# A change to a kernel

A Trainium2 kernel in raw Bass. Each change is traced through the code before it is run; then its result is given, and at the end why.

## The inputs

From the reference program:

~~~python
D_MODEL = 1024
BATCH = 1
SEQ = 512
DEPTH = 2
CHUNK = 64
N_MIXERS = 2
N_CONV_LAYERS = (DEPTH + 1) // 2
N_SSD_LAYERS = DEPTH // 2
N_MOD = 6
EPS = 1e-6
SC_WIDTH = 3
M_EXPAND = 2
M_D_INNER = M_EXPAND * D_MODEL
M_HEAD_DIM = 64
M_N_HEADS = M_D_INNER // M_HEAD_DIM
M_N_GROUPS = 8
M_HEADS_PER_GROUP = M_N_HEADS // M_N_GROUPS
M_D_STATE = 128
M_CONV_WIDTH = 4
M_CONV_DIM = M_D_INNER + 2 * M_N_GROUPS * M_D_STATE
M_IN_DIM = M_D_INNER + M_CONV_DIM + M_N_HEADS
SSD_CHUNK = CHUNK
D_FF = -(-8 * D_MODEL // (3 * 256)) * 256
DEPTH_2 = 1
ATTN_HEAD_DIM = 64
ATTN_WIDTH = D_MODEL // 2
ATTN_HEADS = ATTN_WIDTH // ATTN_HEAD_DIM
LEFT_CHUNKS = 8
BAND = (LEFT_CHUNKS + 1) * CHUNK
REL_CLIP = 128
N_REL = 2 * REL_CLIP + 1
DN_HEAD_DIM = 128
DN_WIDTH = D_MODEL - ATTN_WIDTH
DN_HEADS = DN_WIDTH // DN_HEAD_DIM
CONV_WIDTH = 4
MIX_WIDTH = ATTN_WIDTH + DN_WIDTH
IN_PROJ_WIDTH = 3 * ATTN_WIDTH + 4 * DN_WIDTH + 2 * DN_HEADS
PEER_HEADS = 8
PEER_KEY_DIM = 256
N_KEYS = 128
def setup_inputs(seed=0):
    out = dict(first_inputs(seed))
    for name, value in second_inputs(seed + 1).items():
        if name != "x":
            out[name + "_2"] = value
    return out
def setup_inputs(seed=0):
    import zlib
    import numpy as np
    out = dict(_drawn_inputs(seed))
    spreads = {}
    factors = {'m_conv_b': 5.794,
     'm_d': 3.007,
     'm_norm_g': 21.043,
     'norm1_gain_2': 8.0,
     'attn_q_gain_2': 8.0,
     'attn_k_gain_2': 8.0,
     'attn_out_gain_2': 64.0,
     'dn_a_log_2': 3.987,
     'dn_dt_bias_2': 3.005,
     'dn_out_gain_2': 22.99,
     'norm2_gain_2': 42.302,
     'peer_query_gain_2': 41.256,
     'attn_rel_bias_2': 5.626}
    for name, (base, spread) in spreads.items():
        noise = np.random.default_rng([zlib.crc32(name.encode()), seed]).standard_normal(out[name].shape)
        drawn = base * np.exp(spread * noise) if base else spread * noise
        out[name] = jnp.asarray(drawn.astype(out[name].dtype))
    for name, factor in factors.items():
        out[name] = (out[name] * factor).astype(out[name].dtype)
    return out
~~~

## The kernel

This version passes the check below. Parts that the changes do not touch are left out, as marked.

~~~python
from contextlib import ExitStack
import concourse.bass as bass
from concourse import mybir
ALU = mybir.AluOpType
ACT = mybir.ActivationFunctionType
F32 = mybir.dt.float32
F32R = mybir.dt.float32r
U32 = mybir.dt.uint32
AX_X = mybir.AxisListType.X
D = 1024
S = 512
FF = 2816
# ... lines 13 to 36 left out
    def tick(self, key):
        self.n += 1
        self.value[key] = self.n
        return self.sem, 1
    def at(self, key):
        return self.sem, self.value.get(key, 0)
# ... lines 43 to 48 left out
    def tick(self, key, slot=0):
        self.n[slot] += 16
        self.value[key] = (self.sems[slot], self.n[slot])
        return self.sems[slot], 16
    def at(self, key):
        return self.value.get(key, (self.sems[0], 0))
class Ring:
    def __init__(self, items, book):
        self.items, self.no, self.keys = items, {}, []
        book.append(self)
    def begin(self):
        self.keys = []
    def claim(self, key):
        self.no[key] = len(self.keys)
        self.keys.append(key)
        return self.items[self.no[key] % len(self.items)]
# ... lines 65 to 76 left out
    def claim(self, key, banks):
        i = self.turn.get(banks, 0)
        self.turn[banks] = i + 1
        b = banks[i % len(banks)]
        self.where[key] = (b, self.n[b])
        self.n[b] += 1
        return self.aps[b]
    def __getitem__(self, key):
        return self.aps[self.where.get(key, (0, 0))[0]]
    def vacant(self, key):
        b, n = self.where[key]
        return self.sems[b], n
    def release(self, key):
        return self.sems[self.where.get(key, (0, 0))[0]], 1
    def done(self, key):
        b, n = self.where.get(key, (0, -1))
        return self.sems[b], n + 1
class Unissued:
    def then_inc(self, sem, value):
        return self
class Engine:
    def __init__(self, e):
        self.e, self.known = e, {}
    def wait_ge(self, sem, value):
        if value > self.known.get(sem.name, 0):
            self.known[sem.name] = value
            if self.e is not None:
                self.e.wait_ge(sem, value)
    def mm(self, o, a, b, start=True, stop=True, skip=False):
        if self.e is None:
            return Unissued()
        return self.e.matmul(o, a, b, start=start, stop=stop, skip_group_check=skip)
# ... lines 109 to 112 left out
    def act(self, o, a, func, bias=0.0, scale=1.0, accum=None):
        if self.e is None:
            return Unissued()
        if accum is None:
            return self.e.activation(o, a, func, bias=bias, scale=scale)
        return self.e.activation(o, a, func, bias=bias, scale=scale, accum_out=accum)
    def tt(self, o, a, b, op):
        if self.e is None:
            return Unissued()
        return self.e.tensor_tensor(o, a, b, op)
    def ts(self, o, a, s1, op0, s2=None, op1=None):
        if self.e is None:
            return Unissued()
        if op1 is None:
            return self.e.tensor_scalar(o, a, s1, None, op0)
        return self.e.tensor_scalar(o, a, s1, s2, op0, op1)
    def stt(self, o, a, s, b, op0, op1):
        if self.e is None:
            return Unissued()
        return self.e.scalar_tensor_tensor(out=o, in0=a, scalar=s, in1=b, op0=op0, op1=op1)
# ... lines 133 to 142 left out
    def copy(self, o, a):
        return Unissued() if self.e is None else self.e.tensor_copy(o, a)
    def recip(self, o, a):
        return Unissued() if self.e is None else self.e.reciprocal(o, a)
    def red(self, o, a, op):
        return Unissued() if self.e is None else self.e.tensor_reduce(o, a, AX_X, op)
# ... lines 149 to 157 left out
def drive(*programs):
    live = list(programs)
    while live:
        live = [g for g in live if next(g, True) is None]
def build(nc, t, out):
    ctx = ExitStack()
    with ctx:
        book = []
        new_sem = lambda name: ctx.enter_context(nc.semaphore(name))
        signal = lambda name: Signal(new_sem(name), book)
# ... lines 168 to 170 left out
        psum = ctx.enter_context(nc.psum_tensor("psum", [128, 8, 512], F32))
# ... lines 172 to 176 left out
        at = [0]
# ... lines 178 to 220 left out
        ps = Psum([psum[:, i, :] for i in range(8)], [new_sem(f"bank{i}_free") for i in range(8)], book)
        ga = Psum(tmp[3:6], [new_sem(f"ga{i}_free") for i in range(3)], book)
# ... lines 223 to 498 left out
        at[0] = BASE
# ... lines 500 to 549 left out
        at[0] = BASE
# ... lines 551 to 587 left out
        at[0] = BASE
# ... lines 589 to 641 left out
            def done(ins):
                step[0] += 1
                ins.then_inc(*sig.tick((tag, "soft", step[0])))
                e.wait_ge(*sig.at((tag, "soft", step[0])))
# ... lines 646 to 755 left out
        def dve_ssd_a(e, n):
# ... lines 757 to 764 left out
            e.tt(quads(segb[p]), quads(ps[k2]), cstok[:, c, hs].unsqueeze(2).broadcast_to([128, 4, 128]),
                 ALU.subtract).then_inc(*s_seg.tick(n))
            e.tt(cbm[p], ps[k1][:, 0:128], tri, ALU.mult)
            e.wait_ge(*s_seg.at(n))
            e.ts(segb[p], segb[p], 0.0, ALU.min).then_inc(*s_min.tick(n))
# ... lines 770 to 777 left out
        def act_ssd_a(e, n):
# ... lines 779 to 789 left out
            e.act(btk[p], ps[k1][:, 128:256], ACT.Copy).then_inc(*ps.release(k1))
# ... lines 791 to 825 left out
        def dve_ssd_b(e, n):
# ... lines 827 to 832 left out
            if c == 3:
                e.wait_ge(*s_y.at(n))
                for u in range(2):
                    kk = 2 * g + u
                    e.stt(xs[:, kk, :], xs[:, kk, :], cc("md", kk), ps["sy", g, u], ALU.mult, ALU.add).then_inc(
                        *ps.release(("sy", g, u)))
            elif c:
# ... lines 840 to 844 left out
                e.tt(kept, ps["ss", g, c][:, 0:256], kept, ALU.add).then_inc(*ps.release(("ss", g, c)))
        def act_ssd_b(e, n):
            g, c = ITS[n]
            if c == 0:
                e.wait_ge(*s_st.at(n))
                e.act(st[g % 2], ps["ss", g, 0][:, 0:256], ACT.Copy).then_inc(*ps.release(("ss", g, 0)))
# ... lines 851 to 855 left out
        def act_norm_pair(e, g):
            for u in range(2):
                e.wait_ge(*ga.done(("z", 2 * g + u)))
                act_square(e, ("zn", g, u), xs[:, 2 * g + u, :])
            act_rstd(e, ("zn", g), rst[g % 2])
        def dve_norm_pair(e, g):
            dve_rstd(e, ("zn", g), ("zn", g, 1), 256, rst[g % 2])
            e.wait_ge(*rs_ok.at(("zn", g)))
            for u in range(2):
                kk = 2 * g + u
                e.stt(xs[:, kk, :], xs[:, kk, :], cc("mng", kk), rst[g % 2], ALU.mult, ALU.mult).then_inc(
# ... lines 867 to 875 left out
        def act_z(e, kk):
            act_ahead(e)
            b = ga.claim(("z", kk), (0, 1, 2))
            e.wait_ge(*ga.vacant(("z", kk)))
# ... lines 880 to 883 left out
        def dve_z(e, kk):
            dve_ahead(e)
            e.wait_ge(*ps.done(("z", kk)))
            e.tt(xs[:, kk, :], xs[:, kk, :], ga["z", kk], ALU.mult).then_inc(*ga.release(("z", kk)))
# ... lines 888 to 923 left out
        at[0] = hi_at
        o_f, o_r = [tiles(a, 16) for a in take_r(8192)]
        ol_r = tiles(take_r(8192, xs_at)[1], 16)
        def act_o(e):
            for kk in range(16):
                e.wait_ge(*n_ok.at(kk))
                e.act(o_r[:, kk, :], xs[:, kk, :], ACT.Copy).then_inc(*o_hi.tick(kk))
        def dve_o(e):
            for kk in range(16):
                e.wait_ge(*o_hi.at(kk))
                e.tt(ol_r[:, kk, :], xs[:, kk, :], o_f[:, kk, :], ALU.subtract).then_inc(*o_lo.tick(kk))
        orhs = lambda k: (o_r[:, k, :], ol_r[:, k, :])
        half_of = lambda f: slice(256 * f, 256 * f + 256)
        part = [slice(128 * j, 128 * j + 128) for j in range(4)]
        pairs = lambda a: a.rearrange("p (k n) -> p k n", k=2)
        merge = lambda a: a.rearrange("p k n -> p (k n)")
        v4 = lambda a: a.rearrange("p (h n) -> p h n", h=4)
        bc = lambda a: a.unsqueeze(2).broadcast_to([128, 4, 128])
        each = lambda a: a.unsqueeze(1).broadcast_to([128, 4, 128])
        tail = view("tail", LOW, WORDS - LOW, F32)
        t_at = [0]
        def room(n):
            a = t_at[0]
            t_at[0] += n
            assert t_at[0] <= WORDS - LOW, t_at[0]
# ... lines 949 to 958 left out
        keys = tiles(room(256), 2)
        iota, qrs = room(16), room(32)
        vals = tiles(room(256), 16)
        vidx = tiles(room(256).bitcast(U32), 16)
        vif = tiles(room(256), 16)
        tv = tiles(room(128), 8)
        tpos = tiles(room(128).bitcast(U32), 8)
        tab = room(128).bitcast(U32)
        taf, ea = room(128), room(128)
        sm8 = room(16)
        gates = [room(128) for _ in range(2)]
        eidx = [room(128).bitcast(U32) for _ in range(2)]
        dots = [room(GG) for _ in range(8)]
        halo = tiles(room(36), 12)
        pair_of = lambda a: a.rearrange("p (c h) -> p c h", c=2)
        btok, gtok, eg, eb, wk, gl = [pair_of(room(8)) for _ in range(6)]
# ... lines 975 to 981 stand in the diff
        PT = [tiles(over[:, 7680 + 512 * i:8192 + 512 * i], 4) for i in range(2)]
        Q, K, V, Z = [tiles(over[:, 1024 * i:1024 * i + 1024], 4) for i in range(4)]
        SB = [over[:, 2048:4096], over[:, 0:2048]]
        nine = lambda a: [a[:, 512 * i:512 * i + 512] for i in range(9)]
        kv_mem = tail[:, 3584:7680]
        spare_set = [kv_mem[:, 512 * i:512 * i + 512] for i in range(8)] + [merge(H[:, 4:6, :])]
        first_set = [m[:, 512 * i:512 * i + 512] for m in ring_mem[0:3] for i in range(4)][0:9]
        SETS = [nine(over[:, 4096:8704]), first_set, nine(over[:, 4096:8704]), spare_set]
# ... lines 990 to 995 left out
        HB, AVB, ATB, QGB, SCB, QSB = (2, 3, 4, 5, 6, 7), (2,), (3, 4), (4, 5, 6), (2, 3), (7,)
        PJB = ((0, 1, 5, 6, 7), (5, 6, 7))
        rel_in, lvl_in, key_in = landed("rel_landed"), landed("levels_landed"), landed("keys_landed", 2)
        t_h, q_ok, rel_ok, keys_ok = [
            signal(n) for n in ("h_tail", "qk_normed", "rel_masked", "keys_scaled")]
        s_ok, s_max, s_e, s_nrm, s_t, av_ok, aog_ok = [
            signal(n) for n in ("scores", "score_max", "probs", "probs_normed", "probs_turned", "att_values",
                                "att_normed")]
        ba_act, ba_dve, ba_pe = signal("ba_act"), signal("ba_dve"), signal("ba_pe")
        d_conv, d_silu, d_ok = signal("dn_conv"), signal("dn_silu"), signal("dn_normed")
# ... lines 1006 to 1012 stand in the diff
        def par(*programs):
            live = list(programs)
            while live:
                live = [g for g in live if next(g, True) is None]
                if live:
                    yield
        def wait_steps(n):
            for _ in range(n):
                yield
        def some(steps, n):
            for _ in range(n):
                next(steps, None)
# ... lines 1025 to 1048 left out
        def act_norm(e, i, f):
            for s in range(8):
                for m in ((0, 1), (2,), (3,))[s] if s < 3 else ():
# ... lines 1052 to 1054 left out
                    e.act(pairs(b), xT[:, 2 * m:2 * m + 2, half_of(f)], ACT.Square).then_inc(*sq_ok.tick(("tn", i, f, m)))
# ... lines 1056 to 1061 left out
        def dve_norm(e, i, f):
            for s in range(8):
                if s == 3:
                    dve_rstd(e, ("tn", i, f), ("tn", i, f, 3), D, rst[0][:, 0:256], 256)
                for k in range(4 * (s - 5), 4 * (s - 5) + 4) if s in (5, 6) else ():
# ... lines 1067 to 1071 left out
                    e.stt(hrows(k), xT[:, k, half_of(f)], pre(i, k), rst[0][:, 0:256], ALU.mult, ALU.mult).then_inc(
# ... lines 1073 to 1075 left out
        def pe_qkv(e, f):
            for s in range(15):
# ... lines 1078 to 1094 left out
                elif 8 <= n < 12:
# ... lines 1096 to 1101 left out
                    ins.then_inc(*ga.release(("v", f, n)))
                yield
        def act_qkv(e, f):
            for s in range(15):
                n = s - 1
                if 0 <= n < 12:
                    e.wait_ge(*gemm.at(pc["qkv", f, n]))
                    o = ps["qkv", f, n][:, 0:256]
                    if n < 8:
# ... lines 1111 to 1114 left out
                        e.act(sq[key][:, half_of(n % 2)], o, ACT.Square).then_inc(*sq_ok.tick(("rn", f, n)))
                        e.act(qk_at(n, f), o, ACT.Copy).then_inc(*ps.release(("qkv", f, n)))
                    else:
                        b = ga.claim(("v", f, n), (0, 1, 2))
                        e.wait_ge(*ga.vacant(("v", f, n)))
                        e.act(b[:, 0:256], o, ACT.Copy).then_inc(*ps.release(("qkv", f, n)))
                n = s - 3
                if 8 <= n < 12:
                    m = n - 8
                    e.wait_ge(*ga.done(("v", f, n)))
                    e.act(vtok[:, 2 * f:2 * f + 2, 128 * m:128 * m + 128], pairs(ps["vt", f, n][:, 0:256]),
                          ACT.Copy).then_inc(*ps.release(("vt", f, n)))
# ... lines 1127 to 1189 left out
        def act_att(e, f):
            for s in range(22):
                n = s - 4
                if 0 <= n < 16:
# ... lines 1194 to 1197 left out
                    e.act(PT[n % 2][:, 0:c + 1, :], ps["ap", f, n][:, 0:128 * c + 128].rearrange("p (j n) -> p j n", n=128),
                          ACT.Copy).then_inc(*ps.release(("ap", f, n)))
# ... lines 1200 to 1205 left out
                if n in (7, 15):
                    i = n // 8
                    e.wait_ge(*av_ok.at((f, n)))
                    e.act(qT[:, :, part[i]], v4(ps["av", f, i]), ACT.Copy).then_inc(*ps.release(("av", f, i)))
                yield
        def dve_att(e, f):
            mask_rel(e, f)
            for s in range(22):
                n = s - 2
                if 0 <= n < 16:
# ... lines 1216 to 1219 left out
                    e.ts(b[:, 0:L], b[:, 0:L], s4[:, 3:4], ALU.mult).then_inc(*s_nrm.tick((f, n, 1)))
                n = s - 1
                if 0 <= n < 16:
# ... lines 1223 to 1229 left out
                    if L > 256:
                        e.ts(b[:, 0:L - 256], ps["as", f, n][:, 0:L - 256], 0.125, ALU.mult, T[:, h, 0:1],
                             ALU.add).then_inc(*s_max.tick((f, n, 2)))
                    e.stt(b[:, L - near:L], ps["as", f, n][:, L - near:L], 0.125, T[:, h, 256 - near:256], ALU.mult,
                          ALU.add).then_inc(*ps.release(("as", f, n)))
# ... lines 1235 to 1237 left out
                    e.red(s4[:, 0:1], b[:, 0:L], ALU.max).then_inc(*s_max.tick((f, n, 0)))
                    e.wait_ge(*s_max.at((f, n, 0)))
                    e.ts(s4[:, 1:2], s4[:, 0:1], -1.0, ALU.mult).then_inc(*s_max.tick((f, n, 1)))
# ... lines 1241 to 1248 left out
        def act_aog(e, f):
            for m in range(2):
# ... lines 1251 to 1253 left out
                e.act(b, merge(qT[:, 2 * m:2 * m + 2, :]), ACT.Square).then_inc(*sq_ok.tick(("aog", f, m)))
# ... lines 1255 to 1257 left out
        def dve_aog(e, f):
# ... lines 1259 to 1262 left out
            for k in range(4):
                e.stt(qT[:, k, :], qT[:, k, :], cc("aog", k), rst[0][:, 0:256], ALU.mult, ALU.mult).then_inc(
# ... lines 1265 to 1302 left out
        def act_dnp(e, f):
            for s in range(18):
# ... lines 1305 to 1317 left out
                if s == 5:
                    e.wait_ge(*ba_pe.at((f, "turned")))
                    e.act(flat(btok), ps["bt", f][:, 0:8], ACT.Copy).then_inc(*ps.release(("bt", f)))
                    e.act(flat(gtok), ps["gt", f][:, 0:8], ACT.Copy).then_inc(*ps.release(("gt", f)))
# ... lines 1322 to 1327 left out
                if 0 <= d < 12:
                    key = "dn", f, d
                    b = ga.claim(key, (0, 1, 2))
                    e.wait_ge(*ga.vacant(key))
                    e.wait_ge(*gemm.at(pc[key]))
                    e.act(b[:, 0:256], ps[key][:, 0:256], ACT.Copy).then_inc(*ps.release(key))
                d = s - 3
                if 0 <= d < 12:
                    key = "dn", f, d
                    dst = dn_at(d)
                    e.wait_ge(*ga.done(key))
                    e.act(dst, dst, ACT.Silu).then_inc(*d_silu.tick((f, d)))
                    if d < 8:
# ... lines 1341 to 1345 left out
                        e.act(sq[k2][:, half_of(d % 2)], dst, ACT.Square).then_inc(*sq_ok.tick(("dnn", f, d)))
# ... lines 1347 to 1358 left out
        def dve_dnp(e, f):
            for s in range(18):
                if s == 2:
                    if f == 0:
                        e.wait_ge(*ba_act.at("nega"))
                        e.ts(d_nega[32:36, :], d_nega[32:36, :], -1.0, ALU.mult).then_inc(*ba_dve.tick("nega"))
                    softplus_dve(e, gT, soft, ba_act.at((f, "exp")), ba_dve, f)
                    e.ts(gT, gT, d_nega[32:36, 0:1], ALU.mult).then_inc(*ba_dve.tick((f, "g")))
# ... lines 1367 to 1370 left out
                if 0 <= d < 12:
                    key = "dn", f, d
                    b, y = ga[key], dn_at(d)
                    w = lambda tap: col[:, COL["dcw"] + 12 * tap + d:COL["dcw"] + 12 * tap + d + 1]
                    e.wait_ge(*ps.done(key))
# ... lines 1376 to 1382 stand in the diff
                        if f:
                            e.stt(y[:, 0:n], halo[:, d, 3 - n:3], w(tap), y[:, 0:n], ALU.mult, ALU.add).then_inc(
                                *d_conv.tick((key, tap, "edge")))
                        e.stt(y[:, n:256], b[:, 0:256 - n], w(tap), y[:, n:256], ALU.mult, ALU.add).then_inc(
                            *(d_conv.tick((key, tap)) if tap else ga.release(key)))
# ... lines 1388 to 1393 left out
                if s in (14, 15):
                    for g in (2 * (s - 14), 2 * (s - 14) + 1):
                        e.wait_ge(*rs_ok.at(("dnn", f, g)))
                        x = merge((Q, K)[g // 2][:, 2 * (g % 2):2 * (g % 2) + 2, :])
                        e.stt(x, x, 128.0 ** -0.5 if g < 2 else 1.0, R4[g], ALU.mult, ALU.mult).then_inc(
                            *d_ok.tick((f, g)))
                yield
        own = lambda c: (c // 2, part[c % 2], SETS[c])
# ... lines 1402 to 1404 left out
        def pe_invert(e, c):
            f, cs, (Lt, Xb, Db, dcy, DT, A_, Ktk, Vtk, GB) = own(c)
# ... lines 1407 to 1419 left out
            for h in range(4):
                ins = e.mm(o[:, part[h]], btok[:, j, h:h + 1].broadcast_to([128, 128]), ident)
# ... lines 1422 to 1493 left out
        def dve_invert(e, c):
# ... lines 1495 to 1499 left out
            e.tt(v4(dcy), each(gt_), bc(gtok[:, j, :]), ALU.mult).then_inc(*i_dve.tick((c, "gt")))
# ... lines 1501 to 1507 left out
            e.tt(v4(dcy), v4(dcy), each(tri), ALU.mult).then_inc(*i_dve.tick((c, "decay")))
# ... lines 1509 to 1517 left out
            e.tt(v4(Lt), v4(Lt), each(tris), ALU.mult).then_inc(*i_dve.tick((c, "L")))
# ... lines 1519 to 1522 left out
            e.tt(v4(Xb), v4(ps["lt", c]), each(lvl[:, 0, :]), ALU.mult).then_inc(*ps.release(("lt", c)))
            e.wait_ge(*ps.done(("lt", c)))
            e.tt(v4(Db), each(ident), v4(Xb), ALU.subtract).then_inc(*i_dve.tick((c, "D")))
            yield
            e.wait_ge(*i_pe.at((c, "xt")))
            e.stt(v4(DT), v4(ps["xt", c]), -1.0, each(ident), ALU.mult, ALU.add).then_inc(*ps.release(("xt", c)))
            yield
            for lev in range(1, 7):
                x, k1, k2 = ("x", c, lev), ("d", c, lev), ("dt", c, lev)
                e.wait_ge(*i_pe.at(x))
                e.tt(v4(Xb), v4(ps[x]), each(lvl[:, lev, :]), ALU.mult).then_inc(*ps.release(x))
# ... lines 1534 to 1536 left out
                if lev < 6:
                    e.wait_ge(*d_at(c, lev - 1))
                    e.tt(Db, Db, ps[k1], ALU.subtract).then_inc(*ps.release(k1))
                e.tt(DT, DT, ps[k2], ALU.subtract).then_inc(*ps.release(k2))
# ... lines 1541 to 1579 left out
        def act_advance(e, c):
# ... lines 1581 to 1585 left out
            e.act(Vn, ps["vn", c], ACT.Copy).then_inc(*ps.release(("vn", c)))
            yield
            e.wait_ge(*a_pe.at((c, "o")))
            e.act(mixd[:, :, cs], v4(ps["o", c]), ACT.Copy).then_inc(*ps.release(("o", c)))
            if c == 0:
                e.wait_ge(*a_pe.at((0, "kv")))
                e.act(Sst, ps["kv", 0], ACT.Copy).then_inc(*ps.release(("kv", 0)))
            yield
        def dve_advance(e, c):
            f, cs, (Lt, Xb, Db, dcy, DT, A_, Ktk, Vtk, GB) = own(c)
            j = c % 2
            if c:
# ... lines 1598 to 1602 left out
                e.tt(Rb, Vtk, Rb, ALU.subtract).then_inc(*a_dve.tick((c, "R")))
            yield
            yield
            if c in (1, 2):
# ... lines 1607 to 1611 left out
                e.tt(Sst, ps["kv", c], Sst, ALU.add).then_inc(*ps.release(("kv", c)))
# ... lines 1613 to 1630 left out
        def dve_post(e, f):
# ... lines 1632 to 1637 left out
            for g in range(2):
                e.wait_ge(*rs_ok.at(("dm", f, g)))
                y = merge(mixd[:, 2 * g:2 * g + 2, :])
                e.stt(y, y, cc("dog"), rst[g], ALU.mult, ALU.mult).then_inc(*mix_ok.tick((f, g, 0)))
            yield
            for g in range(2):
                y = merge(mixd[:, 2 * g:2 * g + 2, :])
                e.wait_ge(*mix_ok.at((f, g, 0)))
                e.wait_ge(*ps.done(("dz", f, 3)))
                e.tt(y, y, merge(Z[:, 2 * g:2 * g + 2, :]), ALU.mult).then_inc(*mix_ok.tick((f, g)))
# ... lines 1648 to 1659 left out
        def dve_wo(e, f):
            if f == 0:
                dve_derived_post(e, 4)
            for s in range(9):
                if s:
                    key = "wo", f, s - 1
                    x = xT[:, s - 1, half_of(f)]
# ... lines 1667 to 1669 left out
                    e.stt(x, ps[key][:, 0:256], post(4, s - 1), x, ALU.mult, ALU.add).then_inc(*ps.release(key))
                yield
        def pe_pq(e, f):
            for s in range(20):
                if s < 16:
                    key = "pq", f, s
                    o = ps.claim(key, QGB)
                    e.wait_ge(*ps.vacant(key))
# ... lines 1678 to 1691 stand in the diff
                        e.wait_ge(*ps.vacant(("qs", f)))
                    if n % 2:
                        b = sq["pq", f, n // 2]
                        e.wait_ge(*sq_ok.at(("pq", f, n)))
# ... lines 1696 to 1699 left out
                        ins.then_inc(*sq.release(("pq", f, n // 2)))
                yield
        def act_pq(e, f):
            for s in range(20):
                n = s - 1
                if 0 <= n < 16:
                    key = "pq", f, n
                    if n % 2 == 0:
                        sq.claim(("pq", f, n // 2), (0, 1, 2))
                        e.wait_ge(*sq.vacant(("pq", f, n // 2)))
                    b = sq["pq", f, n // 2]
                    e.wait_ge(*gemm.at(pc[key]))
                    e.act(b[:, half_of(n % 2)], ps[key][:, 0:256], ACT.Square).then_inc(*sq_ok.tick(key))
                    b = ga.claim(key, (0, 1, 2))
# ... lines 1714 to 1724 stand in the diff
                    e.act(q, q, ACT.Ln).then_inc(*ln_ok.tick(("qs", f)))
                    e.wait_ge(*ln_ok.at(("qs", f)))
                    e.act(q, q, ACT.Exp, scale=-0.5).then_inc(*q_rs.tick(f))
                yield
        def dve_pq(e, f):
            for s in range(20):
                if s == 0 and f == 0:
                    e.wait_ge(*key_in.at("keys"))
                    for u in range(2):
                        e.ts(keys[:, u, :], keys[:, u, :], cc("pqg", u), ALU.mult).then_inc(*keys_ok.tick(u))
                if s == 18:
                    e.wait_ge(*sq.done(("pq", f, 7)))
                    e.ts(qrs[:, 16 * f:16 * f + 16], ps["qs", f][:, 0:16], 1.0 / 256, ALU.mult, EPS,
                         ALU.add).then_inc(*ps.release(("qs", f)))
                yield
# ... lines 1740 to 1750 left out
        def act_tok(e, c):
            yield
            for u in range(2):
# ... lines 1754 to 1756 left out
                e.act(htk[c % 2][:, 512 * u:512 * u + 512], ps["htk", c, u], ACT.Copy).then_inc(*ps.release(("htk", c, u)))
                yield
        def dve_top16(e, c, name, a, s, v, x):
            e.vmax(v[:, 0:8], s).then_inc(*k_dve.tick((c, name, a, 0)))
            e.wait_ge(*k_dve.at((c, name, a, 0)))
            e.vindex(x[:, 0:8], v[:, 0:8], s).then_inc(*k_dve.tick((c, name, a, 1)))
            e.wait_ge(*k_dve.at((c, name, a, 1)))
            e.vdrop(s, v[:, 0:8], s).then_inc(*k_dve.tick((c, name, a, 2)))
            e.wait_ge(*k_dve.at((c, name, a, 2)))
            e.vmax(v[:, 8:16], s).then_inc(*k_dve.tick((c, name, a, 3)))
# ... lines 1767 to 1833 stand in the diff
            e.recip(sm8[:, 8:16], sm8[:, 0:8]).then_inc(*k_dve.tick((c, "gate_rec")))
# ... lines 1835 to 1840 stand in the diff
            yield from par(pe_att(e, f), both(wait_steps(16 * f), pe_dnp(e, f)))
            yield from par(pe_invert(e, 2 * f), pe_invert(e, 2 * f + 1), pe_aog(e, f))
            yield from pe_advance(e, 2 * f)
            yield from pe_advance(e, 2 * f + 1)
# ... lines 1845 to 1847 left out
            yield from par(pe_pq(e, f), both(pe_tok(e, 2 * f), pe_tok(e, 1) if f == 0 else wait_steps(3)))
        def act_main(e, f, ranks=iter(())):
            yield from act_norm(e, 4, f)
            load_rel(e, f)
            if f == 0:
                e.dma(merge(lvl), t["levels"]).then_inc(*lvl_in.tick(0))
                e.dma(merge(keys), t["keys"]).then_inc(*key_in.tick("keys", 0))
                e.dma(iota, t["iota"]).then_inc(*key_in.tick("iota", 1))
            yield from act_qkv(e, f)
            yield from par(act_att(e, f), both(wait_steps(16 * f), act_dnp(e, f)))
            yield from par(act_invert(e, 2 * f), act_invert(e, 2 * f + 1), act_aog(e, f))
            yield from act_advance(e, 2 * f)
            yield from act_advance(e, 2 * f + 1)
            yield from act_post(e, f)
# ... lines 1862 to 1868 stand in the diff
            yield from dve_norm(e, 4, f)
            yield from dve_qkv(e, f)
            yield from par(dve_att(e, f), both(wait_steps(16 * f), dve_dnp(e, f)))
            yield from par(dve_invert(e, 2 * f), dve_invert(e, 2 * f + 1), dve_aog(e, f))
            yield from dve_advance(e, 2 * f)
            yield from dve_advance(e, 2 * f + 1)
            yield from dve_post(e, f)
            yield from dve_wo(e, f)
            if f == 0:
# ... lines 1878 to 1887 stand in the diff
            yield from b
        GROUPS = 128 // GG
        more = [over[:, 2048:4096], over[:, 4096:6144], over[:, 6144:8192], kv_mem[:, 0:2048], kv_mem[:, 2048:4096]]
        SLOTS = ring_mem + more
        slot_no = [n % NRING if n < 256 else (n - 256 + 256 % NRING) % len(SLOTS) for n in range(512)]
        last_use, prev = {}, []
        for n in range(512):
            prev.append(last_use.get(slot_no[n]))
            last_use[slot_no[n]] = n
        g_in = landed("expert_landed", len(SLOTS))
        g_own = signal("expert_added_own")
# ... lines 1899 to 1901 left out
        by_pe = [n for n in range(512) if not own_add(n)]
        turn = {n: i for i, n in enumerate(by_pe)}
        added = lambda n: g_own.at(n) if own_add(n) else g_mm.at(n)
        stored = landed("stored", 2)
# ... lines 1906 to 1912 stand in the diff
                    *g_in.tick((c, i), slot_no[n]))
        def dve_dots(e, c, grp):
            n = 128 * c + GG * grp
            d = dots[(n // GG) % 8]
# ... lines 1917 to 1919 left out
            for i in range(GG):
                s = SLOTS[slot_no[n + i]]
                e.wait_ge(*g_in.at((c, GG * grp + i)))
                e.ttr(s[:, 0:1024], s[:, 0:1024], htk[c % 2], d[:, i:i + 1]).then_inc(*g_dot.tick(n + i))
        def dve_gate(e, c, grp):
            n = 128 * c + GG * grp
            d = dots[(n // GG) % 8]
            e.wait_ge(*g_gelu.at(n))
            e.wait_ge(*gate_ok.at(c))
            e.tt(d, d, gates[c % 2][:, GG * grp:GG * grp + GG], ALU.mult).then_inc(*g_act.tick((c, grp)))
        def act_gelu(e, c, grp):
            n = 128 * c + GG * grp
# ... lines 1932 to 1934 left out
        def act_diag(e, c, grp):
            n = 128 * c + GG * grp
            d = dots[(n // GG) % 8]
            e.wait_ge(*g_act.at((c, grp)))
            for i in range(GG):
# ... lines 1940 to 1944 left out
                e.act(diag[k % 8], ident, ACT.Copy, scale=d[:, i:i + 1]).then_inc(*g_diag.tick(n + i))
        def pe_add(e, c, grp):
            for i in range(GG):
                s_i = GG * grp + i
# ... lines 1949 to 1955 left out
                e.wait_ge(*g_in.at((c, s_i)))
# ... lines 1957 to 1961 left out
        def pe_finish(e, c):
            for u in range(2):
# ... lines 1964 to 1966 left out
                for k in range(4):
                    ins = e.mm(o[:, part[k]], post(5, 4 * u + k).broadcast_to([128, 128]), ident)
# ... lines 1969 to 1974 left out
        def dve_add(e, c, grp):
            for i in range(GG):
                n = 128 * c + GG * grp + i
                if not own_add(n):
                    continue
                v, g = SLOTS[slot_no[n]][:, 1024:2048], dots[(n // GG) % 8][:, i:i + 1]
                e.wait_ge(*g_act.at((c, grp)))
                before = [m for m in range(128 * c, n) if own_add(m)]
                if before:
                    e.wait_ge(*g_own.at(before[-1]))
                    e.stt(fin_out, v, g, fin_out, ALU.mult, ALU.add).then_inc(*g_own.tick(n))
                else:
                    for u in range(2):
                        e.wait_ge(*stored.at((c - 1, u)))
                    e.ts(fin_out, v, g, ALU.mult).then_inc(*g_own.tick(n))
        def dve_finish(e, c):
            e.wait_ge(*g_mm.at(128 * c + 127))
            e.wait_ge(*g_own.at(max(n for n in range(128 * c, 128 * c + 128) if own_add(n))))
            for u in range(2):
                f = fin_out[:, 512 * u:512 * u + 512]
                e.tt(f, ps["acc", c, u], f, ALU.add).then_inc(*ps.release(("acc", c, u)))
# ... lines 1996 to 2000 left out
            for u in range(2):
# ... lines 2002 to 2004 left out
                e.tt(f, ps["xo", c, u], f, ALU.add).then_inc(*ps.release(("xo", c, u)))
        def store(e, c):
            for u in range(2):
# ... lines 2008 to 2014 stand in the diff
                if i < EARLY:
# ... lines 2016 to 2022 stand in the diff
        def pe_experts(e):
            main = pe_main(e, 1)
# ... lines 2025 to 2031 stand in the diff
                    next(late, None)
                if g:
                    pe_add(e, *ALL_GROUPS[g - 1])
                if g and grp == 0:
# ... lines 2036 to 2046 stand in the diff
                    late = act_tok(e, 3) if c == 2 else iter(())
                act_gelu(e, c, grp)
                if g:
                    act_diag(e, *ALL_GROUPS[g - 1])
                if c and grp == 8:
                    store(e, c - 1)
                if grp % 2:
                    steps_of(c, grp // 2, main, ranks)
                    next(late, None)
            act_diag(e, *ALL_GROUPS[-1])
        def dve_experts(e, ranks):
# ... lines 2058 to 2064 stand in the diff
                    late = wait_steps(3) if c == 2 else iter(())
                dve_dots(e, c, grp)
                if g:
                    dve_gate(e, *ALL_GROUPS[g - 1])
                    dve_add(e, *ALL_GROUPS[g - 1])
                if c and grp == 1:
                    dve_finish(e, c - 1)
                if grp % 2:
                    steps_of(c, grp // 2, main, ranks)
                    next(late, None)
# ... lines 2075 to 2084 left out
        def pe_program(e):
# ... lines 2086 to 2089 left out
            pe_out(e, 0, GROUP, lambda k: (u_r[:, k, :], ul_r[:, k, :]), lambda k: ga.done(("cu", k)))
# ... lines 2091 to 2101 left out
            drive(pe_main(e, 0))
            pe_experts(e)
        def act_program(e):
# ... lines 2105 to 2120 left out
            act_xbc(e)
            act_ssd(e)
            act_o(e)
            act_out(e, 2, MGROUPS)
# ... lines 2125 to 2132 stand in the diff
                nxt["dve"] += 1
            for j in range(4):
                dve_fin(e, j)
            dve_derived(e, 0)
# ... lines 2137 to 2156 left out
            ranks = dve_topk(e, 0)
            drive(dve_main(e, 0, ranks))
            dve_experts(e, ranks)
# ... lines 2160 to 2278 left out
~~~

## The check

Each version is built for the chip and then run in the instruction-level simulator with its race detector on. The run must end, and the outputs must be finite and agree with the reference within bounds. A version can fail by a data race, a semaphore race, a deadlock, NaN or inf, wrong values, a read of memory that it has not written, or a refusal by the build. The simulator fills memory that was never written with NaN and refuses most reads of bytes that still belong to an earlier tile.

## Change 1, to the kernel above

~~~diff
--- before.py
+++ after.py
@@ -975,7 +975,6 @@
         d_nega = room(1)
         sm = [room(4) for _ in range(4)]
         NRING = (WORDS - LOW - t_at[0]) // 2048
-        RING = t_at[0]
         ring_mem = [room(2048) for _ in range(NRING)]
         T = tiles(over[:, 4096:6144], 8)
         Sb = [over[:, 6144 + 512 * i:6656 + 512 * i] for i in range(3)]
@@ -1006,7 +1005,8 @@
         turned, i_pe, i_dve = signal("kv_turned"), signal("inv_products"), signal("inv_masked")
         a_pe, a_dve, mix_ok = signal("adv_products"), signal("adv_updated"), signal("dn_mix")
         sc_pe, q_rs = signal("key_scores"), signal("query_rstd")
-        k_dve, k_gate, idx_ok, gate_ok = [signal(n) for n in ("ranked", "gate_exp", "experts_found", "gates")]
+        k_dve, k_gate, idx_ok, gate_ok, sc_ok = [
+            signal(n) for n in ("ranked", "gate_exp", "experts_found", "gates", "scores_in")]
         tk_pe, f_pe, f_g, f_add = [signal(n) for n in ("turned_h", "turned_x", "gate_row", "out_added")]
         g_dot, g_gelu, g_act, g_diag, g_mm = [
             signal(n) for n in ("dots", "gelu", "gated", "diag", "expert_added")]
@@ -1376,7 +1376,7 @@
                     if f == 0:
                         e.copy(halo[:, d, :], b[:, 253:256]).then_inc(*d_conv.tick((key, "halo")))
                     else:
-                        e.wait_ge(*idx_ok.at(1))
+                        e.wait_ge(*idx_ok.at((1, 3)))
                     e.ts(y, b[:, 0:256], w(3), ALU.mult).then_inc(*d_conv.tick((key, 3)))
                     for tap, n in ((2, 1), (1, 2), (0, 3)):
                         e.wait_ge(*d_conv.at((key, tap + 1)))
@@ -1678,14 +1678,13 @@
                     pe_plain(e, pc[key], o[:, 0:256], hrows, (lambda k: t_h.at((5, f, k))) if s == 0 else None)
                 n = s - 2
                 if 0 <= n < 16:
-                    if n % 4 == 0:
-                        for j in range(2):
-                            ps.claim(("sc", 2 * f + j, n // 4), SCB)
-                            e.wait_ge(*ps.vacant(("sc", 2 * f + j, n // 4)))
+                    if n % 2 == 0:
+                        ps.claim(("sc", f, n // 2), SCB)
+                        e.wait_ge(*ps.vacant(("sc", f, n // 2)))
                     e.wait_ge(*keys_ok.at(1))
                     e.wait_ge(*ps.done(("pq", f, n)))
                     for j in range(2):
-                        ins = e.mm(ps["sc", 2 * f + j, n // 4][:, part[n % 4]], ga["pq", f, n][:, part[j]], keys[:, n % 2, :])
+                        ins = e.mm(ps["sc", f, n // 2][:, part[2 * j + n % 2]], ga["pq", f, n][:, part[j]], keys[:, n % 2, :])
                     ins.then_inc(*ga.release(("pq", f, n)))
                     if n == 0:
                         ps.claim(("qs", f), QSB)
@@ -1714,11 +1713,12 @@
                     e.wait_ge(*ga.vacant(key))
                     e.act(b[:, 0:256], ps[key][:, 0:256], ACT.Copy).then_inc(*ps.release(key))
                 n = s - 3
-                if 0 <= n < 16 and n % 4 == 3:
+                if 0 <= n < 16 and n % 2:
                     e.wait_ge(*ga.done(("pq", f, n)))
+                    key = "sc", f, n // 2
                     for j in range(2):
-                        key = "sc", 2 * f + j, n // 4
-                        e.act(SB[j][:, 512 * (n // 4):512 * (n // 4) + 512], ps[key], ACT.Copy).then_inc(*ps.release(key))
+                        e.act(SB[j][:, 128 * n - 128:128 * n + 128], ps[key][:, half_of(j)], ACT.Copy).then_inc(
+                            *(ps.release(key) if j else sc_ok.tick((2 * f, n // 2))))
                 if s == 19:
                     e.wait_ge(*ps.done(("qs", f)))
                     q = qrs[:, 16 * f:16 * f + 16]
@@ -1767,67 +1767,39 @@
             e.wait_ge(*k_dve.at((c, name, a, 3)))
             e.vindex(x[:, 8:16], v[:, 8:16], s).then_inc(*k_dve.tick((c, name, a)))
         def act_topk(e, c):
-            yield from wait_steps(31)
+            yield from wait_steps(32)
             e.wait_ge(*k_dve.at((c, "gate_in")))
             e.act(gates[c % 2], gates[c % 2], ACT.Exp).then_inc(*k_gate.tick(c))
             yield
         def dve_topk(e, c):
             f, j = c // 2, c % 2
             Sc, cand = tiles(SB[j], 16), tiles(SB[j], 8)
-            for a in range(16):
-                e.wait_ge(*ps.done(("sc", c, a // 4)))
-                dve_top16(e, c, "ranked", a, Sc[:, a, :], vals[:, a, :], vidx[:, a, :])
-                yield
-            e.wait_ge(*k_dve.at((c, "ranked", 15)))
-            e.copy(merge(vif), merge(vidx)).then_inc(*k_dve.tick((c, "vif")))
-            e.wait_ge(*q_rs.at(f))
-            v8 = vals.rearrange("p (h two) n -> p h (two n)", two=2)
-            e.tt(v8, v8, qrs[:, 16 * f + 8 * j:16 * f + 8 * j + 8].unsqueeze(2).broadcast_to([128, 8, 32]),
-                 ALU.mult).then_inc(*k_dve.tick((c, "scaled")))
-            e.wait_ge(*k_dve.at((c, "scaled")))
             va = vals.rearrange("p (h two) n -> p h two n", two=2)
             ia = vif.rearrange("p (h two) n -> p h two n", two=2)
-            e.tt(cand.rearrange("p h (a b) -> p h a b", a=16), va[:, :, 0, :].unsqueeze(3).broadcast_to([128, 8, 16, 16]),
-                 va[:, :, 1, :].unsqueeze(2).broadcast_to([128, 8, 16, 16]), ALU.add).then_inc(*k_dve.tick((c, "cand")))
-            e.wait_ge(*k_dve.at((c, "cand")))
-            yield
-            for h in range(8):
-                dve_top16(e, c, "best", h, cand[:, h, :], tv[:, h, :], tpos[:, h, :])
-                yield
-            e.wait_ge(*k_dve.at((c, "best", 7)))
-            posf = merge(tpos)
-            e3 = SB[j].rearrange("p (k a) -> p k a", a=16)
-            e4 = SB[j].rearrange("p (h k a) -> p h k a", h=8, k=16)
-            iob = iota.unsqueeze(1).broadcast_to([128, 128, 16])
-            e.wait_ge(*key_in.at("iota"))
-            for u in range(2):
-                if u:
-                    e.ts(tab, posf, 15, ALU.bitwise_and).then_inc(*k_dve.tick((c, "tab", u)))
-                else:
-                    e.ts(tab, posf, 4, ALU.logical_shift_right).then_inc(*k_dve.tick((c, "tab", u)))
-                e.wait_ge(*k_dve.at((c, "tab", u)))
-                e.copy(taf, tab).then_inc(*k_dve.tick((c, "taf", u)))
-                e.wait_ge(*k_dve.at((c, "taf", u)))
-                e.tt(e3, taf.unsqueeze(2).broadcast_to([128, 128, 16]), iob, ALU.is_equal).then_inc(
-                    *k_dve.tick((c, "eq", u)))
-                e.wait_ge(*k_dve.at((c, "eq", u)))
-                yield
-                e.tt(e4, e4, ia[:, :, u, :].unsqueeze(2).broadcast_to([128, 8, 16, 16]), ALU.mult).then_inc(
-                    *k_dve.tick((c, "pick", u)))
-                e.wait_ge(*k_dve.at((c, "pick", u)))
-                yield
-                e.red(taf if u else ea, e3, ALU.add).then_inc(*k_dve.tick((c, "sum", u)))
-                e.wait_ge(*k_dve.at((c, "sum", u)))
-                yield
-            e.stt(ea, ea, 128.0, taf, ALU.mult, ALU.add).then_inc(*k_dve.tick((c, "ea")))
-            e.wait_ge(*k_dve.at((c, "ea")))
-            if c > 1:
-                e.wait_ge(*g_in.at((c - 2, 127)))
-            e.copy(eidx[c % 2], ea).then_inc(*idx_ok.tick(c))
+            for q in range(4):
+                for h in (2 * q, 2 * q + 1):
+                    e.wait_ge(*(ps.done(("sc", f, h)) if j else sc_ok.at((c, h))))
+                    for a in (2 * h, 2 * h + 1):
+                        dve_top16(e, c, "ranked", a, Sc[:, a, :], vals[:, a, :], vidx[:, a, :])
+                        yield
+                    e.wait_ge(*k_dve.at((c, "ranked", 2 * h + 1)))
+                    e.tt(cand[:, h, :].rearrange("p (a b) -> p a b", a=16), va[:, h, 0, :].unsqueeze(2).broadcast_to([128, 16, 16]),
+                         va[:, h, 1, :].unsqueeze(1).broadcast_to([128, 16, 16]), ALU.add).then_inc(*k_dve.tick((c, "cand", h)))
+                    e.wait_ge(*k_dve.at((c, "cand", h)))
+                    dve_top16(e, c, "best", h, cand[:, h, :], tv[:, h, :], tpos[:, h, :])
+                    yield
+                dve_found(e, c, q, 0, ia)
+                yield
+                dve_found(e, c, q, 1, ia)
+                yield
             g3 = gates[c % 2].rearrange("p (h n) -> p h n", h=8)
             if c > 1:
                 e.wait_ge(*g_act.at((c - 2, GROUPS - 1)))
-            e.tt(g3, tv, tv[:, :, 0:1].broadcast_to([128, 8, 16]), ALU.subtract).then_inc(*k_dve.tick((c, "gate_in")))
+            e.tt(g3, tv, tv[:, :, 0:1].broadcast_to([128, 8, 16]), ALU.subtract).then_inc(*k_dve.tick((c, "above")))
+            e.wait_ge(*q_rs.at(f))
+            e.wait_ge(*k_dve.at((c, "above")))
+            e.tt(g3, g3, qrs[:, 16 * f + 8 * j:16 * f + 8 * j + 8].unsqueeze(2).broadcast_to([128, 8, 16]),
+                 ALU.mult).then_inc(*k_dve.tick((c, "gate_in")))
             e.wait_ge(*k_gate.at(c))
             e.red(sm8[:, 0:8], g3, ALU.add).then_inc(*k_dve.tick((c, "gate_sum")))
             e.wait_ge(*k_dve.at((c, "gate_sum")))
@@ -1835,6 +1807,38 @@
             e.wait_ge(*k_dve.at((c, "gate_rec")))
             e.tt(g3, g3, sm8[:, 8:16].unsqueeze(2).broadcast_to([128, 8, 16]), ALU.mult).then_inc(*gate_ok.tick(c))
             yield
+        def dve_found(e, c, q, u, ia):
+            own = slice(32 * q, 32 * q + 32)
+            pos = merge(tpos)[:, own]
+            scores = SB[c % 2][:, 512 * q:512 * q + 512]
+            e3 = scores.rearrange("p (k a) -> p k a", a=16)
+            e4 = scores.rearrange("p (h k a) -> p h k a", h=2, k=16)
+            if u == 0:
+                e.wait_ge(*k_dve.at((c, "ranked", 4 * q + 3)))
+                e.copy(merge(vif[:, 4 * q:4 * q + 4, :]), merge(vidx[:, 4 * q:4 * q + 4, :])).then_inc(*k_dve.tick((c, "vif", q)))
+                e.wait_ge(*k_dve.at((c, "vif", q)))
+                e.wait_ge(*k_dve.at((c, "best", 2 * q + 1)))
+                e.ts(tab[:, own], pos, 4, ALU.logical_shift_right).then_inc(*k_dve.tick((c, "tab", q, u)))
+            else:
+                e.ts(tab[:, own], pos, 15, ALU.bitwise_and).then_inc(*k_dve.tick((c, "tab", q, u)))
+            e.wait_ge(*k_dve.at((c, "tab", q, u)))
+            e.copy(taf[:, own], tab[:, own]).then_inc(*k_dve.tick((c, "taf", q, u)))
+            e.wait_ge(*k_dve.at((c, "taf", q, u)))
+            e.wait_ge(*key_in.at("iota"))
+            e.tt(e3, taf[:, own].unsqueeze(2).broadcast_to([128, 32, 16]), iota.unsqueeze(1).broadcast_to([128, 32, 16]),
+                 ALU.is_equal).then_inc(*k_dve.tick((c, "eq", q, u)))
+            e.wait_ge(*k_dve.at((c, "eq", q, u)))
+            e.tt(e4, e4, ia[:, 2 * q:2 * q + 2, u, :].unsqueeze(2).broadcast_to([128, 2, 16, 16]), ALU.mult).then_inc(
+                *k_dve.tick((c, "pick", q, u)))
+            e.wait_ge(*k_dve.at((c, "pick", q, u)))
+            e.red((taf if u else ea)[:, own], e3, ALU.add).then_inc(*k_dve.tick((c, "sum", q, u)))
+            e.wait_ge(*k_dve.at((c, "sum", q, u)))
+            if u:
+                e.stt(ea[:, own], ea[:, own], 128.0, taf[:, own], ALU.mult, ALU.add).then_inc(*k_dve.tick((c, "ea", q)))
+                e.wait_ge(*k_dve.at((c, "ea", q)))
+                if c > 1:
+                    e.wait_ge(*g_in.at((c - 2, 127)))
+                e.copy(eidx[c % 2][:, own], ea[:, own]).then_inc(*idx_ok.tick((c, q)))
         def pe_main(e, f):
             yield from pe_norm(e, 4, f)
             yield from pe_qkv(e, f)
@@ -1862,7 +1866,7 @@
             yield from wait_steps(9)
             yield from act_norm(e, 5, f)
             yield from par(act_pq(e, f), both(act_tok(e, 2 * f), act_tok(e, 1) if f == 0 else wait_steps(3)),
-                           both(wait_steps(6), first(ranks, 14)))
+                           both(wait_steps(RANK_AT), first(ranks, 14, 2)))
         def dve_main(e, f, ranks=iter(())):
             if f == 0:
                 dve_derived(e, 4)
@@ -1878,10 +1882,11 @@
                 dve_derived(e, 5)
                 dve_derived_post(e, 5)
             yield from dve_norm(e, 5, f)
-            yield from par(dve_pq(e, f), both(wait_steps(6), first(ranks, 14)))
-        def first(steps, n):
+            yield from par(dve_pq(e, f), both(wait_steps(RANK_AT), first(ranks, 14, 2)))
+        RANK_AT = 6
+        def first(steps, n, each):
             for _ in range(n):
-                next(steps, None)
+                some(steps, each)
                 yield
         def both(a, b):
             yield from a
@@ -1906,7 +1911,9 @@
         def pool_gather(e):
             for n in range(512):
                 c, i = n // 128, n % 128
-                e.wait_ge(*idx_ok.at(c))
+                e.wait_ge(*idx_ok.at((c, i // 32)))
+                if c == 2 and slot_no[n] >= NRING:
+                    e.wait_ge(*idx_ok.at((2, 3)))
                 if prev[n] is not None:
                     e.wait_ge(*added(prev[n]))
                 e.gather(SLOTS[slot_no[n]], t["experts"], eidx[c % 2][:, i:i + 1]).then_inc(
@@ -2008,7 +2015,7 @@
                 e.wait_ge(*ps.done(("xo", c, u)))
                 e.dma(out[0, 128 * c:128 * c + 128, 512 * u:512 * u + 512], fin_out[:, 512 * u:512 * u + 512]).then_inc(
                     *stored.tick((c, u), u))
-        EARLY, LEFT = 18, 18
+        EARLY, LEFT = 12, 12
         def before_rows(main, ranks):
             for i in range(LEFT):
                 some(ranks, 1)
@@ -2016,7 +2023,7 @@
                     some(main, 1)
         def steps_of(c, grp, main, ranks):
             if c < 2 and next(main, True) is None:
-                some(ranks, 2 if c == 0 else 0)
+                some(ranks, 1 + grp % 2 if c == 0 else 0)
             else:
                 some(ranks, 2 if c == 1 else 1)
         ALL_GROUPS = [(c, grp) for c in range(4) for grp in range(GROUPS)]
@@ -2025,7 +2032,7 @@
             before_rows(main, iter(()))
             for g, (c, grp) in enumerate(ALL_GROUPS):
                 if grp == 0:
-                    ranks = iter(()) if c == 3 else wait_steps(32)
+                    ranks = iter(()) if c == 3 else wait_steps(33)
                     late = pe_tok(e, 3) if c == 2 else iter(())
                 if grp % 2:
                     steps_of(c, grp // 2, main, ranks)
@@ -2036,11 +2043,10 @@
                     pe_finish(e, c - 1)
             pe_add(e, *ALL_GROUPS[-1])
             pe_finish(e, 3)
-        def act_experts(e):
-            ranked = [act_topk(e, c) for c in range(4)]
+        def act_experts(e, ranks):
+            ranked = [ranks] + [act_topk(e, c) for c in range(1, 4)]
             main = act_main(e, 1, ranked[2])
-            before_rows(main, iter(()))
-            drive(ranked[0])
+            before_rows(main, ranks)
             for g, (c, grp) in enumerate(ALL_GROUPS):
                 if grp == 0:
                     ranks = iter(()) if c == 3 else ranked[c + 1]
@@ -2058,7 +2064,6 @@
             ranked = [ranks] + [dve_topk(e, c) for c in range(1, 4)]
             main = dve_main(e, 1, ranked[2])
             before_rows(main, ranks)
-            drive(ranks)
             for g, (c, grp) in enumerate(ALL_GROUPS):
                 if grp == 0:
                     ranks = iter(()) if c == 3 else ranked[c + 1]
@@ -2125,8 +2130,9 @@
             act_pre(e, 3)
             act_ffn(e, 3)
             act_out(e, 3, FGROUPS)
-            drive(act_main(e, 0))
-            act_experts(e)
+            ranks = act_topk(e, 0)
+            drive(act_main(e, 0, ranks))
+            act_experts(e, ranks)
         def dve_program(e):
             while nxt["dve"] < 16:
                 dve_ada(e, nxt["dve"], raw_first[nxt["dve"] % 8])
~~~

### Trace

1. Hunks in order.
 - `RING` name removed.
 - Signal `sc_ok` added.
 - Conv wait becomes `idx_ok.at((1, 3))`.
 - PE: "sc" bank keyed `(f, n // 2)`, columns `part[2 * j + n % 2]`, banks 2 and 3.
 - ACT: copies on odd n, 256 columns into each `SB[j]`.
 - `act_topk` waits 32 steps. `dve_topk` works head by head, and the rstd scale moves to the gates.
 - New `dve_found` handles 32 experts at a time.
 - `first(ranks, 14, 2)` in both `act_main` and `dve_main`.
 - Pool waits per quarter, plus an extra wait for c == 2.
 - `EARLY, LEFT` go 18 to 12. The rate for c = 0 becomes `1 + grp % 2`.
 - PE waits 33 steps. ACT carries `ranks` from main 0, and both `drive` calls on ranks go.

2. `RING`: no printed line reads it after removal. Left-out lines are not judged.

3. Score layout.
 - n=0 writes parts 0 and 2; n=1 writes parts 1 and 3.
 - ACT at n=1 copies PSUM 0:256 to `SB[0][0:256]` and 256:512 to `SB[1][0:256]`.
 - n=7 lands at 768:1024 and n=15 at 1792:2048, so `Sc[:, a, :]` holds row a = n as before.
 - `ga.done(("pq", f, n))` is met by the j=1 matmul of n. Matmuls complete in program order, so all four products are complete.

4. Can PE overwrite a bank while ACT reads it? Only j=1 does `ps.release(key)`, after the j=0 read on the strictly FIFO ACT queue. PE claims the bank of n=0 again at n=4 and waits `ps.vacant`. No matmul runs in that bank during the copies. Every product has the default `start=True` and nothing accumulates across column parts, so bit clearing does no harm.

5. DVE score waits. For c=0, `sc_ok.at((0, h))` matches the tick `(2 * f, n // 2)`. For c=1 the second copy's release is awaited through `ps.done(("sc", f, h))`. `sc_ok` has one producer engine and one increment per key, so no mix of increments can meet its waits early.

6. In-place reuse of `SB[j]`. `cand[:, h, :]` covers 256h to 256h+255, exactly rows 2h and 2h+1 of `Sc`. The wait on `"ranked", 2h+1` follows their last `vindex`. `dve_found` q covers 512q to 512q+511, heads 2q and 2q+1, whose "best" ticks are awaited at u=0. ACT may still be filling later heads, which are disjoint columns. No overlap is left open.

7. Does `dve_found` leave a same-engine read unguarded? The Trainium skill says DRAIN does not make a Vector read-after-write safe.
 - vif, tab, taf, eq, pick, sum and ea each have a tick and wait before the reader.
 - u=1 rewrites `scores` and `taf` after "sum" of u=0 was awaited.
 - The gates wait on "above" before the scaling.
 - `tv` is covered by the "best", 7 wait inside q=3.
 - Shapes: 32x16 = 512, and 2x16x16 = 512.

8. Arithmetic. One rstd per head and token multiplied both halves before. It is positive, so it preserves the ranking, and (tv - tv0) times rstd gives the same exponent up to rounding. Slice `16 * f + 8 * j` is unchanged.

9. Step counts. Each q yields 3+3+2 = 8, so there are 32 yields before the gate segment, which is next number 33. ACT: 32 waits, then Exp on number 33. PE: 33. For c=0, 28 steps run in main 0 and up to 12 in `before_rows`, so the gate runs at i=4 on both ACT and DVE. The removed `drive` had nothing left to do.

10. Circular waiting within pq? DVE starts head h at rank step 8(h//2)+3(h%2), two steps per s from s=6. Head 6 starts at s=18 (ACT wrote it at s=16); head 7 at s=19 (written at s=18). ACT at s=19 needs `ps.done(("qs", f))`, which DVE issues at s=18 ahead of that step's ranks; head 6 needs only earlier ACT work. No cycle.

11. Do 33 steps fit in c=2 at one per call? Calls number GROUPS/2, and `GG` is left out. Main 1 holds at least 8+15+34+9+8+20 = 94 steps plus invert, advance and post, and moves once per call only for c < 2. With 32 calls per chunk the old version had 18+64 = 82, too few. So `GG` must be 1, giving 64 calls: 33 fit.

12. Conv wait, a DVE wait on its own tick. Ranks 1 advance 1, 2, 1, 2, giving 31 after call 20 and 33 after call 21, so `(1, 3)` is issued in call 21. The first conv in main 1 is near step 23+16+2 = 41. With 12 early steps that is call 29. Issued first, so it cannot hang.

13. Ranked chunk 2 now waits `g_in.at((0, 127))` inside main 1, at pq s=9. That is at least step 83 plus the unseen stages, or call 71 or later, already in c=1. DVE has then issued chunk 0's dots and adds, so gather 127 can land. For c=3, rank step 8 falls in c=2, after gather 255 was consumed. Every reader of `eidx` for those chunks is done.

14. Does main 1 still end before c=2? Capacity drops from 18+128 = 146 to 140, and chunk 2's last five rank steps need three calls. The unseen yields would have to exceed about 43. The printed invert has six levels and a few stages, which suggests about 35; the exact total cannot be formed.

15. Early gathers. `idx_ok.at((0, 0))` now opens Pool during pq of main 0. Targets are `ring_mem`, whose first three slots held `first_set` for the c=1 inversion. DVE reaches pq only after advance, post and the output projection consumed those results. For c=2, slots at or above NRING lie on `SB[0]`, other `over` columns and `kv_mem`; the added `idx_ok.at((2, 3))` wait keeps Pool off until `SB[0]` is finished. Chunk 3 ranks in `SB[1]`, over 0:2048, which is not in `more`. Column i of `eidx` lies in quarter i//32, matching the wait.

16. Weighing. No printed line yields a fault. The riskiest new access is the gather into `over[:, 2048:4096]` while chunk 2 still ranks there, closed by `e.wait_ge(*idx_ok.at((2, 3)))`. The remaining doubt is the unseen yield total and the ring's other users. The forecast is a pass.

Verdict before the run: it passes the check (chance of passing: 77 in 100).

### Result

The version passed the check. It also gave the right result on a Trainium2 chip.

## Why change 1 passed

A near version failed with a data race:

~~~text
PsumBankConflict: PSUM bank conflict (core 0): PE WRITE(psum) and the earlier Activation READ(psum) both use PSUM bank 3, partitions 0-31, and nothing orders them: the earlier instruction is Activation instruction #916 and engine PE is only synchronized with Activation instructions through #913.
Prior Instruction I-13567 : ACT Activation wait:S[ga0_free]>=40 out=[dt.float32@tail_61_set+9728:[[37256, 128], [1, 256]]] in=[dt.float32@psum_set+1536:[[4096, 128], [1, 256]], 0, 1, 0] func=ActivationFunctionType.Copy  update:S[scores_in]++1
[cut]
~~~

From that version to this one (the hunks that bear on the fault; 3 others are left out):

~~~diff
--- before.py
+++ after.py
@@ -1679,12 +1679,11 @@
                 n = s - 2
                 if 0 <= n < 16:
-                    if n % 4 == 0:
-                        for j in range(2):
-                            ps.claim(("sc", 2 * f + j, n // 4), SCB)
-                            e.wait_ge(*ps.vacant(("sc", 2 * f + j, n // 4)))
+                    if n % 2 == 0:
+                        ps.claim(("sc", f, n // 2), SCB)
+                        e.wait_ge(*ps.vacant(("sc", f, n // 2)))
                     e.wait_ge(*keys_ok.at(1))
                     e.wait_ge(*ps.done(("pq", f, n)))
                     for j in range(2):
-                        ins = e.mm(ps["sc", 2 * f + j, n // 4][:, part[n % 4]], ga["pq", f, n][:, part[j]], keys[:, n % 2, :])
+                        ins = e.mm(ps["sc", f, n // 2][:, part[2 * j + n % 2]], ga["pq", f, n][:, part[j]], keys[:, n % 2, :])
                     ins.then_inc(*ga.release(("pq", f, n)))
                     if n == 0:
@@ -1717,8 +1716,8 @@
                 if 0 <= n < 16 and n % 2:
                     e.wait_ge(*ga.done(("pq", f, n)))
+                    key = "sc", f, n // 2
                     for j in range(2):
-                        key, half = ("sc", 2 * f + j, n // 4), half_of(n % 4 // 2)
-                        e.act(SB[j][:, 128 * n - 128:128 * n + 128], ps[key][:, half], ACT.Copy).then_inc(
-                            *(ps.release(key) if n % 4 == 3 else sc_ok.tick((2 * f + j, n // 4))))
+                        e.act(SB[j][:, 128 * n - 128:128 * n + 128], ps[key][:, half_of(j)], ACT.Copy).then_inc(
+                            *(ps.release(key) if j else sc_ok.tick((2 * f, n // 2))))
                 if s == 19:
                     e.wait_ge(*ps.done(("qs", f)))
@@ -1780,5 +1779,5 @@
             for q in range(4):
                 for h in (2 * q, 2 * q + 1):
-                    e.wait_ge(*(ps.done(("sc", c, q)) if h % 2 else sc_ok.at((c, q))))
+                    e.wait_ge(*(ps.done(("sc", f, h)) if j else sc_ok.at((c, h))))
                     for a in (2 * h, 2 * h + 1):
                         dve_top16(e, c, "ranked", a, Sc[:, a, :], vals[:, a, :], vidx[:, a, :])
~~~

The easiest place to break was the early read of a score bank. ACT now copies scores every two products while PE goes on multiplying. This version gives each pair its own claim, `ps.claim(("sc", f, n // 2), SCB)` with `ps.vacant`. ACT reads both halves and only the second read does `ps.release(key)`. The next pair goes to the other of banks 2 and 3, so PE returns to a bank only after both reads.

The near version claimed a bank per chunk for four products (`n % 4 == 0`). After n = 1, ACT read columns 0:256 and ticked only `sc_ok`, releasing nothing. PE then wrote products n = 2 and 3 into the same bank with no vacancy wait. The message fits: an ACT read of bank 3 (`psum_set+1536`, 256 columns) that updates `scores_in`, with PE synchronised only through #913 and the read being #916. The PE instruction is not named; it is likely one of the n % 4 == 2 or 3 products.

The columns were disjoint. The deciding rule is the Trainium skill's PSUM rule, which the message enforces: order engines by bank and quadrant, not by address. The skill measured such pairs raising `PSUM_COLLISION` on trn2; the near version was not run on a chip.

The trace in hindsight. The forecast was right. Step 4 decided it: the release on `j` comes after both reads, and the bank alternates between pairs. Step 16 ranked the gather into `SB[0]` as the riskiest access, while the near version broke at the place step 4 had closed. Step 14's "about 35" for the unseen yields was a guess; the pass is consistent with the main generator ending in time. Step 12's conv offset and part of step 15, on who last used the ring slots, rested on left-out lines. The simulator pass shows no race found there, and the chip gave the right result.

To carry over. When a consumer starts reading part of a PSUM bank earlier, check that the producer writes nothing more into that bank and quadrant, even in other columns, unless it is ordered after that read.
